# A change to a kernel

A Trainium2 kernel in raw Bass. Each change is traced through the code before it is run; then its result is given, and at the end why.

## The inputs

From the reference program:

~~~python
D_MODEL = 1024
BATCH = 1
SEQ = 512
DEPTH = 1
GRID_W = 64
CTX_LEN = 256
N_BRANCH = 4
MIX_WIDTH = D_MODEL // N_BRANCH
POOL_WINDOWS = (2, 4, 8, 16)
POOL_GROUPS = len(POOL_WINDOWS)
FNET_GROUPS = 4
HYENA_ORDER = 2
HYENA_BANDS = 16
HYENA_POS_DIM = 1 + 2 * HYENA_BANDS
HYENA_FILTER_HIDDEN = 64
HYENA_DECAY_TARGET = 1e-2
HYENA_FAST_DECAY = 0.3
HYENA_SLOW_DECAY = 1.5
HYENA_DECAY_SHIFT = 0.05
SHORT_CONV = 3
NA_HEAD_DIM = 64
NA_HEADS = MIX_WIDTH // NA_HEAD_DIM
NA_WIN_H = 8
NA_WIN_W = 16
FFN_HIDDEN = 2816
EPS = 1e-6
NEG_INF = -1e30
POOL_OFF = 0
FNET_OFF = POOL_OFF + MIX_WIDTH
HYENA_OFF = FNET_OFF + MIX_WIDTH
NA_OFF = HYENA_OFF + 3 * MIX_WIDTH
GATE_OFF = NA_OFF + 3 * MIX_WIDTH
IN_WIDTH = GATE_OFF + N_BRANCH * D_MODEL
N_MIXERS = 2
N_META = 16
FOX_HEADS = 16
FOX_HEAD_DIM = D_MODEL // FOX_HEADS
FOX_Q_BLOCK = 128
HGRN_EXPAND = 128
HGRN_HEADS = D_MODEL // HGRN_EXPAND
HGRN_DK = HGRN_EXPAND
HGRN_DV = D_MODEL // HGRN_HEADS
HGRN_CHUNK = 64
def setup_inputs(seed=0):
    out = dict(first_inputs(seed))
    for name, value in second_inputs(seed + 1).items():
        if name != "x":
            out[name + "_2"] = value
    return out
def setup_inputs(seed=0):
    import zlib
    import numpy as np
    out = dict(_drawn_inputs(seed))
    spreads = {}
    factors = {'ctx': 3.453,
     'b_mod': 4.329,
     'norm1_g': 8.0,
     'norm2_g': 7.646,
     'pool_scale': 8.0,
     'hyena_conv_b': 8.0,
     'hyena_filt_w1': 5.405,
     'hyena_filt_b1': 8.0,
     'hyena_filt_w2': 5.805,
     'hyena_filt_b2': 8.0,
     'hyena_filt_w3': 5.415,
     'hyena_filt_b3': 8.0,
     'hyena_freq': 8.0,
     'na_rpb': 8.0,
     'ffn_conv_b': 8.0,
     'attn_norm_2': 8.0,
     'ffn_norm_2': 3.906,
     'final_norm_2': 2.888,
     'fox_q_norm_2': 8.0,
     'fox_k_norm_2': 8.0}
    for name, (base, spread) in spreads.items():
        noise = np.random.default_rng([zlib.crc32(name.encode()), seed]).standard_normal(out[name].shape)
        drawn = base * np.exp(spread * noise) if base else spread * noise
        out[name] = jnp.asarray(drawn.astype(out[name].dtype))
    for name, factor in factors.items():
        out[name] = (out[name] * factor).astype(out[name].dtype)
    return out
~~~

## The kernel

This version passes the check below. Parts that the changes do not touch are left out, as marked.

~~~python
import math
import numpy as np
import concourse.bass as bass
from concourse import mybir
from concourse.alu_op_type import AluOpType as ALU
F32 = mybir.dt.float32
F32R = mybir.dt.float32r
ACT = mybir.ActivationFunctionType
AX = mybir.AxisListType
L = 512
NT = 528
D = 1024
# ... lines 13 to 34 left out
class Queue:
    def __init__(self, sem):
        self.sem, self.items, self.last = sem, [], None
    def put(self, fn, after=(), chain=True, sem=None, amount=1):
        waits = [t for t in after if t is not None]
        if chain and self.last is not None:
            waits.append(self.last)
        for t in waits:
            t.used = True
        tok = Tok(fn, waits, sem or self.sem, amount)
        self.items.append(tok)
        self.last = tok
        return tok
# ... lines 48 to 65 left out
def build(nc, A, out):
    U8 = 1024
    base = (nc.sbuf_base + 31) // 32 * 32
    def sbt(name, shape, dt, off):
        return nc.alloc_sbuf_tensor_at(name, shape, dt, offset=base + off)
    PS = nc.alloc_psum_tensor("PS", [128, 4096], F32)
    def bank(b, n=512, p0=0, p1=128, off=0):
        return PS[p0:p1, b * 512 + off:b * 512 + off + n]
    def sem(name):
        return nc.alloc_semaphore(name)
    PE, V, S, G, SP = (Queue(sem(n)) for n in ("s_pe", "s_dve", "s_act", "s_pool", "s_sp"))
    def mm(o, l, r, start, stop, after=()):
        NPE[0] += 2 if l.dtype == F32 else 1
        return PE.put(lambda e: e.matmul(o, l, r, start=start, stop=stop), after, chain=False)
    def tr(o, i, ident, after=()):
        NPE[0] += 1
        return PE.put(lambda e: e.transpose(o, i, ident), after, chain=False)
    def act(o, i, f, after=(), bias=None, scale=1.0, accum=None):
        kw = {} if bias is None else {"bias": bias}
        if accum is not None:
            kw["accum_out"] = accum
        return S.put(lambda e: e.activation(o, i, f, scale=scale, **kw), after)
    def tt(o, a, b, op, after=(), q=None):
        return (q or V).put(lambda e: e.tensor_tensor(o, a, b, op), after)
    def ts(o, a, s1, s2, op0, op1=None, after=(), q=None):
        if op1 is None:
            return (q or V).put(lambda e: e.tensor_scalar(o, a, s1, None, op0), after)
        return (q or V).put(lambda e: e.tensor_scalar(o, a, s1, s2, op0, op1), after)
    def stt(o, a, s, b, op0, op1, after=()):
        return V.put(lambda e: e.scalar_tensor_tensor(o, a, s, b, op0, op1), after)
    def cp(o, a, after=(), q=None):
        return (q or V).put(lambda e: e.tensor_copy(o, a), after)
    def rcp(o, a, after=()):
        return V.put(lambda e: e.reciprocal(o, a), after)
    def rmax(o, a, after=(), negate=False):
        return V.put(lambda e: e.tensor_reduce(o, a, AX.X, ALU.max, negate=negate), after)
    def memset(q, o, v, after=()):
        return q.put(lambda e: e.memset(o, v), after)
    nload = [0]
    def load(dst, src, after=(), q=None):
        nload[0] += 1
        s = sem(f"ld{nload[0]}")
        return (q or SP).put(lambda e: e.dma_start(dst, src), after, chain=False, sem=s, amount=16)
    VT = sbt("VT", [128, NV], F32, 0)
    ID = sbt("ID", [128, 128], F32, 1024 + 128)
    ONE = sbt("ONE", [128, 128], F32, 1664)
# ... lines 112 to 114 left out
    CACT = sbt("CACT", [128, 16], F32, 4096)
    CTMP = sbt("CTMP", [128, 16], F32, 4160)
    RST = sbt("RST", [128, 528], F32, 4224)
    FIX = 6400
    assert NV * 4 <= 1152
    WS = sbt("WS", [128, 3, 2048], F32, FIX)
    WH = sbt("WH", [128, 2, 2048], F32R, FIX + 24 * U8)
    WL = sbt("WL", [128, 2, 2048], F32R, FIX + 40 * U8)
    XO = FIX + 56 * U8
    XH = sbt("XH", [128, 8, NT], F32R, XO)
    XL = sbt("XL", [128, 8, NT], F32R, XO + 16896)
    SQ = sbt("SQ", [128, 8, NT], F32, XO + 16896)
    ZO = XO + 33792
    HH = sbt("HH", [128, 22, L], F32R, ZO)
    HL = sbt("HL", [128, 22, L], F32R, ZO + 45056)
    X = sbt("X", [128, 8, L], F32, ZO + 90112)
    TO = ZO + 90112 + 16384
    T = [sbt(f"T{i}", [128, L], F32, TO + 2048 * i) for i in range(3)]
    assert base + TO + 3 * 2048 <= nc.sbuf_usable_end, (base + TO + 6144, nc.sbuf_usable_end)
    def vec(name, i=0, p0=0, p1=128):
        c = VOFF[name] + i
        return VT[p0:p1, c:c + 1]
    A1, AC, A2, AF, QG, MOD1 = 0, 8, 16, 24, 32, 40
    t_vec = load(VT[:, :], A["vecs"])
    t_id = load(ID[:, :], A["ident"])
    t_mask = load(MASK[:, :], A["causal"])
    t_one = memset(G, ONE[:, :], 1.0)
# ... lines 142 to 147 left out
    f_in = A["fox_w_in"].rearrange("(k p) n -> p k n", p=128)
# ... lines 149 to 152 left out
    def cols(w, c, n, raw=False, k0=0, k1=8):
        chunks.append((raw, k1 - k0, n, [(0, w[:, k0:k1, c:c + n])]))
    for i in range(8):
        cols(w_mod, 256 * i, 256, raw=True)
    for i in range(8):
        cols(w_in, 256 * i, 256)
    for dd in range(4):
        for b in range(4):
            cols(w_in, 2048 + b * 1024 + dd * 256, 256)
        cols(w_br, dd * 256, 256)
    for i in range(4):
        cols(w_out, 256 * i, 256)
    for f in range(22):
        chunks.append((False, 8, 256, [(0, w_up[:, :, 128 * f:128 * f + 128]),
                                       (128, w_up[:, :, 2816 + 128 * f:2816 + 128 * f + 128])]))
# ... lines 168 to 176 stand in the diff
        chunks.append((False, 8, 256, [(0, u_in[:, :, 128 * f:128 * f + 128]),
                                       (128, u_in[:, :, 2816 + 128 * f:2816 + 128 * f + 128])]))
    for m in range(8):
        for h in range(2):
            cols(u_out, 128 * m, 128, k0=11 * h, k1=11 * h + 11)
    s_ws = [[sem(f"s_ws{i}_{j}") for j in range(2)] for i in range(3)]
    class Stream:
        def __init__(self):
            self.at = -1
            self.loaded = 0
            self.split = 0
            self.landed = {}
            self.left = {}
            self.conv = {}
            self.nconv = 0
            self.done = {}
            self.place = {}
            self.hold = False
            self.at_done = False
        def resume(self):
            self.hold = False
            self.done[self.nconv - 1] = self.done[self.nconv - 2] = PE.last
            self.at_done = True
        def loads(self):
            while self.loaded < len(chunks):
# ... lines 202 to 204 left out
                raw, nk, n, parts = chunks[j]
                after = self.left[j - 3] if j >= 3 else []
                view = WS[:, j % 3, 0:nk * n].rearrange("p (k n) -> p k n", k=nk)
                toks = []
                for x, (c, src) in enumerate(parts):
                    w = src.shape[2]
                    dst = view[:, :, c:c + w]
                    toks.append(SP.put(lambda e, dst=dst, src=src: e.dma_start(dst, src), after, chain=False,
# ... lines 213 to 215 left out
        def convert(self, j):
            raw, nk, n, parts = chunks[j]
# ... lines 218 to 222 left out
            size = nk * n
            src = WS[:, j % 3, 0:size]
            h = act(WH[:, q % 2, 0:size], src, ACT.Copy, after=[*self.landed[j], old])
            lo = tt(WL[:, q % 2, 0:size], src, WH[:, q % 2, 0:size].bitcast(F32), ALU.subtract, after=[h, old])
# ... lines 227 to 229 left out
        def next(self):
            if self.at >= 0:
                if self.at_done:
                    self.at_done = False
                elif self.at in self.conv:
                    self.done[self.conv[self.at][2]] = PE.last
                elif self.at not in self.left:
                    self.left[self.at] = [PE.last]
            self.at += 1
            j = self.at
            self.loads()
            self.convert(j)
            if j + 1 in self.landed and not self.hold:
                self.convert(j + 1)
            self.loads()
            raw, nk, n, parts = chunks[j]
            if raw:
                v = WS[:, j % 3, 0:nk * n].rearrange("p (k n) -> p k n", k=nk)
                return v, None, self.landed[j]
            s = self.place[j]
            vh = WH[:, s, 0:nk * n].rearrange("p (k n) -> p k n", k=nk)
            vl = WL[:, s, 0:nk * n].rearrange("p (k n) -> p k n", k=nk)
            return vh, vl, [self.conv[j][0], self.conv[j][1]]
    W = Stream()
    free = {b: [] for b in range(8)}
    t_rst = [None]
    ring = [0]
    def take(b):
        r = free[b]
        free[b] = []
        return r
    def nextbank(banks=(0, 1, 2)):
        ring[0] += 1
        return banks[ring[0] % len(banks)]
    def prod(o, terms, after=(), first=True, last=True):
        n = len(terms)
        for i, (lh, ll, rh, rl) in enumerate(terms):
            t = mm(o, lh, rh, first and i == 0, False, after if i == 0 else ())
            t = mm(o, lh, rl, False, False)
            t = mm(o, ll, rh, False, last and i == n - 1)
        return t
    def prod32(o, terms, after=()):
# ... lines 272 to 275 left out
    def split(hi, lo, full, after=()):
# ... lines 277 to 279 left out
    class Stats:
        def __init__(self, n, tiles=T):
            self.tiles = tiles
            self.n, self.k, self.free = n, 0, [None, None]
            self.blocks = [(x, min(128, n - x)) for x in range(0, n, 128)]
            self.started = False
        def to_banks(self, tile, t, last):
            fr = [] if self.started else [b for i in range(len(self.blocks)) for b in take(3 + i)]
            for i, (x, w) in enumerate(self.blocks):
                u = mm(bank(3 + i, 1, p1=w), tile[:, x:x + w], ONE[:, 0:1], not self.started, last,
                       [t, t_one, *fr] if i == 0 else ())
            self.started = True
            return u
        def add(self, src, after, direct=False):
            k, n, acc = self.k, self.n, self.tiles[2]
            self.k += 1
            if k == 0:
                self.acc = act(acc[:, 0:n], src, ACT.Square, after=[*after, *t_t, V.last])
                return
            sq = self.tiles[k % 2][:, 0:n]
            s = act(sq, src, ACT.Square, after=[*after, *t_t, self.free[k % 2], *([V.last] if k < 3 else [])])
            if direct:
                self.free[k % 2] = self.to_banks(sq, s, False)
            else:
                self.acc = self.free[k % 2] = tt(acc[:, 0:n], acc[:, 0:n], sq, ALU.add, after=[s, self.acc])
        def end(self, stat):
            blocks = self.blocks
            nb, w = len(blocks), blocks[0][1]
            t = self.to_banks(self.tiles[2], self.acc, True)
            t_t[:] = [t]
            sums = PS[0:w, 1536:1536 + 512 * nb].rearrange("p (i c) -> p i c", c=512)[:, :, 0]
            s = act(stat[0:w, 0:nb], sums, ACT.Sqrt, after=[t, t_eps], bias=SM[0:w, 255:256], scale=1.0 / D)
            for i in range(nb):
                free[3 + i] = [s]
            r = rcp(stat[0:w, 0:nb], stat[0:w, 0:nb], after=[s])
            b = 3
            fr = take(b)
            for i, (x, w) in enumerate(blocks):
                v = ts(RST[0:w, x:x + w], ID[0:w, 0:w], stat[0:w, i:i + 1], None, ALU.mult, after=[t_id, t_rst[0]])
                t = mm(bank(b, w, off=x), ONE[0:w, :], RST[0:w, x:x + w], True, True, [v, *fr])
            t_rst[0] = t
            return b, t
    t_t = []
    def rms_stats(after, src, n, stat, direct=()):
        st = Stats(n)
        for k in range(8):
            st.add(src(k), after[k], k in direct)
        return st.end(stat)
    def rms_apply(st, src, n, c0, scales, shifts, dst, sq, ready=(), full=False):
        b, t = st
        rinv = b if isinstance(b, bass.AP) else bank(b, n)
        toks = []
        late = None
        for k in range(8):
            cell = dst(k) if full else sq[:, k, c0:c0 + n]
            v = stt(cell, src(k), scales(k), rinv, ALU.mult, ALU.mult, after=[t, *ready])
            if full:
                toks.append([v])
                continue
            hi, lo = dst(k)
            if shifts is None:
                h = act(hi, cell, ACT.Copy, after=[v, *ready])
                now = lambda hi=hi, lo=lo, h=h, cell=cell: toks.append(
                    [h, tt(lo, cell, hi.bitcast(F32), ALU.subtract, after=[h])])
            else:
                h = act(hi, cell, ACT.Identity, after=[v, *ready], bias=shifts(k))
                now = lambda hi=hi, lo=lo, h=h, cell=cell, k=k: toks.append(
                    [h, stt(lo, cell, shifts(k), hi.bitcast(F32), ALU.add, ALU.subtract, after=[h])])
            if late:
                late()
            late = now
        if not isinstance(b, bass.AP):
            free[b] = [v]
        if late:
            late()
        return toks
# ... lines 356 to 377 left out
    def modchunk(i):
        w, _, ready = W.next()
        b = MODB - i % 2
        fr = take(b)
# ... lines 382 to 425 left out
    def zone(name, shape, dt, k):
        return sbt(name, shape, dt, ZO + int(k * U8))
# ... lines 428 to 441 left out
    FAB = zone("FAB", [128, 2, L], F32, 81)
    FN = zone("FN", [128, 2, 256], F32, 85)
    l_ft = load(FT[:, :], A["feats"])
    l_w1 = load(FW1[:, :], A["filt_w1"])
    l_w2 = load(FW2[:, :], A["filt_w2"])
    l_w3 = load(FW3[:, :], A["filt_w3"])
    l_fd = load(FD[:, :, :], A["decay"].rearrange("(k p) n -> p k n", p=128))
    W.loads()
    xsrc = A["xT"].rearrange("(k p) n -> p k n", p=128)
    one_row = memset(G, FS1[64:65, :], 1.0)
    l_x = load(X[:, :, :], xsrc, W.landed[1], q=G)
    l_fc = load(FC[:, :, :], A["dft"].rearrange("(k p) n -> p k n", p=128), W.landed[2], q=G)
    def sine(o, pre, bname, after, busy=()):
        a = ts(FA[:, :], pre, vec(bname, 0, 0, 64), vec("f_freq", 0, 0, 64), ALU.add, ALU.mult,
               after=[*after, *busy, t_vec])
        ts(FK[:, :], FA[:, :], 1.0 / TWO_PI, MAGIC, ALU.mult, ALU.add)
        ts(FK[:, :], FK[:, :], -MAGIC, None, ALU.add)
        for c in (C1, C2, C3):
            stt(FA[:, :], FK[:, :], -c, FA[:, :], ALU.mult, ALU.add)
        c = ts(FA[:, :], FA[:, :], 3.1415925, -3.1415925, ALU.min, ALU.max)
        s = act(o, FA[:, :], ACT.Sin, after=[c])
        return a, s
    t = mm(bank(3, p1=64), FW1[:, :], FT[:, :], True, True, [l_ft, l_w1])
    _, s1 = sine(FS1[0:64, :], bank(3, p1=64), "f_b1", [t])
    r = modchunk(0)
    r2 = modchunk(1)
    r()
    xk = lambda k: X[:, k, :]
    t = mm(bank(4, p1=64), FW2[:, :], FS1[0:64, :], True, True, [s1, l_w2])
    _, s2 = sine(FS1[0:64, :], bank(4, p1=64), "f_b2", [t], [s1])
    free[3] = free[4] = [s2]
    r = modchunk(2)
    r2()
# ... lines 475 to 486 stand in the diff
            t = mm(bank(b), FS1[:, 128 * p:128 * p + 128], FW3[:, 512 * o:512 * o + 512], True, True,
                   [s2, one_row, l_w3, *take(b)])
            hv = FH[:, p, o, :]
            v = tt(hv.rearrange("p (d c) -> p d c", d=2), bank(b).rearrange("p (d c) -> p d c", d=2),
                   FD[:, p, :].unsqueeze(1).broadcast_to([128, 2, 256]), ALU.mult, after=[t, l_fd])
# ... lines 492 to 498 stand in the diff
        for o in range(2):
# ... lines 500 to 508 stand in the diff
        c = stt(FN[:, o, :], FN[:, o, :], EPS, bank(absb[o], 256, off=256), ALU.add, ALU.add)
        c = rcp(FN[:, o, :], FN[:, o, :])
        free[absb[o]] = [c]
    mark("modulation of the first norm")
    CTX = zone("CTX", [128, 8, 256], F32, 16)
    g1 = VOFF["norm1_g"]
    for j, col in ((0, A1), (1, AC)):
        v = ts(SM[:, col:col + 8], MT[:, 8:16, j], 1.0, None, ALU.add)
        v = tt(SM[:, col:col + 8], SM[:, col:col + 8], VT[:, g1:g1 + 8], ALU.mult)
    t_a1 = v
    def scal(col):
        return lambda k: SM[:, col + k:col + k + 1]
    def vecs(name):
        return lambda k: vec(name, k)
    def modcol(part, j=0):
        return lambda k: MT[:, 8 * part + k, j:j + 1]
    def xdst(c0, n):
        return lambda k: (XH[:, k, c0:c0 + n], XL[:, k, c0:c0 + n])
    xn = rms_apply(xst, xk, L, 0, scal(A1), modcol(0), xdst(0, L), SQ, [t_a1])
# ... lines 528 to 534 stand in the diff
            free[b] = [v]
    t_filter = v
    t_fpe = t
    l_ctx = load(CTX[:, :, :], A["ctxT"].rearrange("(k p) n -> p k n", p=128), after=[t_fpe], q=G)
# ... lines 539 to 548 stand in the diff
    def terms_t(w, wl, tok, XX=(XH, XL)):
        return [(XX[0][:, k, tok[0]:tok[1]], XX[1][:, k, tok[0]:tok[1]], w[:, k, :], wl[:, k, :])
                for k in range(8)]
    def flat(x):
        return [t for y in x for t in y]
    mark("projections")
    YH = zone("YH", [128, 8, L], F32R, 72)
    YL = zone("YL", [128, 8, L], F32R, 88)
    PU = zone("PU", [128, 2, NT], F32, 47.75)
    FU = zone("FU", [128, 2, L], F32, 43.75)
    HV = zone("HV", [128, 6, L], F32, 52)
    Q1 = zone("Q1", [128, 2, L], F32, 64)
    K1 = zone("K1", [128, 2, L], F32, 68)
    V1 = zone("V1", [128, 4, 256], F32, 20)
    KC = zone("KC", [128, 2, 256], F32, 16)
    VC = zone("VC", [128, 2, 256], F32, 18)
    m1 = memset(G, PU[:, :, 0:8], 0.0, [t_filter, t_fpe])
    m2 = memset(G, PU[:, :, 520:528], 0.0)
    def conv3(dst, src, w, bias, after):
# ... lines 568 to 573 stand in the diff
        if i < 7:
            if i == 0:
                bb = [nextbank(), nextbank()]
                tf = prodk([bank(b) for b in bb], [terms(w, wl, 128 * m) for m in range(2)],
                           [*ready, *take(bb[0]), *take(bb[1])], xn)
            for m in range(2):
                if i == 0:
                    b, t = bb[m], tf
                else:
                    b = nextbank()
                    t = prod(bank(b), terms(w, wl, 128 * m), [*ready, *flat(xn), *take(b)])
# ... lines 585 to 591 stand in the diff
                                            vec("conv_b", c), [t, t_fpe])
                elif i == 5:
                    pj["q", m] = v = act(Q1[:, m, :], bank(b), ACT.Copy, [t], scale=0.125)
                else:
                    pj["k", m] = v = act(K1[:, m, :], bank(b), ACT.Copy, [t])
                free[b] = [v]
            if i == 6:
                for m in range(2):
                    b = nextbank()
                    t = prod(bank(b, 256), terms(w, wl, 128 * m, tok=(0, 256), XX=(HCH, HCL)),
                             [*ready, *flat(cn), *take(b)])
                    pj["kc", m] = v = act(KC[:, m, :], bank(b, 256), ACT.Copy, [t])
                    free[b] = [v]
        else:
            for c in range(4):
                b = nextbank()
                t = prod(bank(b, 256), terms_t(w, wl, (128 * c, 128 * c + 128)), [*ready, *take(b)])
                pj["v", c] = v = act(V1[:, c, :], bank(b, 256), ACT.Copy, [t])
                free[b] = [v]
            for c in range(2):
                b = nextbank()
                t = prod(bank(b, 256), terms_t(w, wl, (128 * c, 128 * c + 128), XX=(HCH, HCL)), [*take(b)])
# ... lines 614 to 630 stand in the diff
        fr = take(b)
        for fb in range(2):
            t = mm(bank(b, 256, off=256 * fb), FU[:, fb, 128 * tb:128 * tb + 128], CC[:, :], True, True,
                   [l_cc, pj["fnet", 0], pj["fnet", 1], *fr])
        ab[tb] = v = cp(AB[:, tb, :, :].rearrange("p f n -> p (f n)"), bank(b), [t, pj["fnet", 1]])
        free[b] = [v]
    ysplit = {}
    for fb in range(2):
        b = nextbank()
        t = prod32(bank(b), [(AB[:, tb, fb, 128 * x:128 * x + 128], CLS[:, tb, 512 * x:512 * x + 512])
                             for tb in range(4) for x in range(2)], [l_cls, ab[3], *take(b)])
        v = cp(T[0][:, :], bank(b), [t])
        free[b] = [v]
        ysplit["f", fb] = [T, v, t]
        if fb == 0:
            a0 = v
            cpx = cp(T[1][:, :], T[0][:, :], [v])
        else:
            t_fn = t
# ... lines 650 to 663 stand in the diff
        tt(P4[:, m, 2:527], P2[:, m, 1:526], P2[:, m, 3:528], ALU.add)
    tt(P8[:, 4:525], P4[:, 1, 2:523], P4[:, 1, 6:527], ALU.add)
    tt(PR[64:128, 1, :], P8[64:128, 4:516], P8[64:128, 12:524], ALU.add)
    cp(PR[0:64, 0, :], P2[0:64, 0, 8:520])
    cp(PR[64:128, 0, :], P4[64:128, 0, 8:520])
    cp(PR[0:64, 1, :], P8[0:64, 8:520])
    tt(PR[:, :, :], PR[:, :, :], CNT[:, :, :], ALU.mult, [l_cnt])
    v = tt(PR[:, :, :], PR[:, :, :], PU[:, :, 8:520], ALU.subtract)
    for m in range(2):
        b = nextbank()
        t = mm(bank(b), PW[:, m, :], PR[:, m, :], True, True, [v, l_pw, *take(b)])
        c = act(T[m][:, :], bank(b), ACT.Copy, [t, *t_fs], scale=vec("pool_scale", m))
# ... lines 676 to 687 stand in the diff
        for g in range(2):
            b = nextbank((3, 4))
            fr = take(b)
            for x in range(4):
                sb_, cb = 2 * g + x // 2, x % 2
                t = tr(bank(b, 128, off=128 * x), zsrc[:, cb, 128 * sb_:128 * sb_ + 128], ID[:, :],
                       [*zt_tok, t_id, *fr, *t_ps])
            v = cp(ZT[:, 2 * g:2 * g + 2, :].rearrange("p s c -> p (s c)"), bank(b), [t, t_ps[0]])
            free[b] = [v]
        t_zt = v
        for j in range(4):
            b = nextbank()
            fr = take(b)
            for kind in range(2):
                for s_ in range(4):
                    t = mm(bank(b, 256, off=256 * kind), DM[:, s_, 512 * kind + 128 * j:512 * kind + 128 * j + 128],
                           ZT[:, s_, :], s_ == 0, s_ == 3, [l_dm, t_zt, *fr])
            a = act(ZS[:, j, :], bank(b), ACT.Copy, [t, t_fs[1], t_ps[1]])
# ... lines 706 to 709 left out
            tt(YP[:, j, 0:256], zc, kc, ALU.mult, [a])
            tt(tp, zs, ks, ALU.mult)
            tt(YP[:, j, 0:256], YP[:, j, 0:256], tp, ALU.subtract)
            tt(YP[:, j, 256:512], zc, ks, ALU.mult)
            tt(tp, zs, kc, ALU.mult)
            t_yp = tt(YP[:, j, 256:512], YP[:, j, 256:512], tp, ALU.add)
        for cb in range(2):
            b = nextbank((5, 6))
            t = prod32(bank(b), [(YP[:, j, 256 * x + 128 * cb:256 * x + 128 * cb + 128],
                                  DM[:, j, 512 * x:512 * x + 512]) for j in range(4) for x in range(2)],
                       [t_yp, *take(b)])
            v = stt(Z1[:, cb, :] if n == 0 else T[cb][:, :], zsrc[:, cb, :], vec("skip", 2 * n + cb), bank(b),
                    ALU.mult, ALU.add, [t, t_ps[0]])
            free[b] = [v]
            if n == 0:
                v = tt(Z1[:, cb, :], Z1[:, cb, :], HV[:, 2 + cb, :], ALU.mult)
            else:
                v = tt(T[cb][:, :], T[cb][:, :], HV[:, 4 + cb, :], ALU.mult)
# ... lines 728 to 785 left out
        fr = [*take(b), *take(b + 1), pj["q", h // 2], pj["k", h // 2], pj["kc", h // 2]]
# ... lines 787 to 796 left out
        free[b] = [c]
# ... lines 798 to 800 left out
        fr = [*take(2), *take(3), p]
# ... lines 802 to 806 left out
        free[2] = free[3] = [s]
# ... lines 808 to 812 left out
        fr = [ready, *take(b), *[pj["v", c] for c in range(4)], pj["vc", 1]]
# ... lines 814 to 840 left out
    for dd in range(4):
        g = GT[dd % 2]
        tg = {}
        for b4 in range(4):
            w, wl, ready = W.next()
# ... lines 846 to 853 left out
        w, wl, ready = W.next()
# ... lines 855 to 873 left out
    MRMS = sbt("MRMS", [128, 16], F32, ZO + 112 * U8 + 192)
    sm = Stats(16, MSQ)
    for k in range(8):
        sm.add(META[:, k, :], [l_meta])
    l_x2 = load(X[:, :, :], xsrc, [t_br], G)
    mark("output projection, residual")
    st = Stats(L)
    for i in range(4):
        w, wl, ready = W.next()
        for m in range(2):
            b = nextbank(allb)
            k = 2 * i + m
            t = prod(bank(b), terms(w, wl, 128 * m, XX=(MGH, MGL)), [*ready, *mg, *take(b)])
            v = stt(X[:, k, :], bank(b), modcol(2)(k), X[:, k, :], ALU.mult, ALU.add, [t, l_x2])
            free[b] = [v]
            st.add(X[:, k, :], [v])
        if i == 0:
            b, t = sm.end(ST)
            t_mrms = cp(MRMS[:, :], bank(b, 16), [t])
            free[b] = [t_mrms]
    t_xfree = PE.last
    mark("norm2")
    xn = rms_apply(st.end(ST), xk, L, 0, scal(A2), modcol(3), xdst(0, L), SQ, [t_a2, t_br])
    def ffn_up(xn, c0, conv):
        out = []
        for f in range(22):
            w, wl, ready = W.next()
            bs = [nextbank(allb), nextbank(allb)]
            ts_ = []
            tm = [terms(w, wl, 128 * m, tok=(c0, c0 + L)) for m in range(2)]
            if f == 0:
                ts_ = [prodk([bank(b) for b in bs], tm, [*ready, *take(bs[0]), *take(bs[1])], xn)] * 2
            for m in range(2 if f else 0):
                ts_.append(prod(bank(bs[m]), tm[m], [*ready, *flat(xn), *take(bs[m])]))
            f1 = T[1 + f % 2][:, :]
            if conv:
                c = conv3(T[0][:, :], bank(bs[1]), [vec("fconv_w", 22 * x + f) for x in range(3)],
                          vec("fconv_b", f), [ts_[1], *out[-4:]])
                s = act(f1, T[0][:, :], ACT.Silu, [c, *out[-4:]])
                v = tt(f1, f1, bank(bs[0]), ALU.mult, [s, ts_[0]])
                free[bs[1]] = [c]
                free[bs[0]] = [v]
            else:
                s = act(f1, bank(bs[0]), ACT.Silu, [ts_[0], *out[-4:]])
                v = tt(f1, f1, bank(bs[1]), ALU.mult, [s, ts_[1]])
                free[bs[0]] = [s]
                free[bs[1]] = [v]
            out += split(HH[:, f, :], HL[:, f, :], f1, [v])
        return out
    def ffn_down(hid, gate, after):
        st = Stats(L)
        for k in range(8):
            b = nextbank(allb)
# ... lines 927 to 933 stand in the diff
            else:
                v = stt(X[:, k, :], bank(b), gate(k), X[:, k, :], ALU.mult, ALU.add, [t])
            free[b] = [v]
            st.add(X[:, k, :], [v])
        return st
    mark("up1")
    hid = ffn_up(xn, 0, True)
    t_upe = PE.last
    mark("down1")
    mk = lambda k: META[:, k, :]
    meta = rms_apply((MRMS[:, :], t_mrms), mk, 16, 0, vecs("attn_g"), None, xdst(0, 16), SQ, [t_upe])
    st = ffn_down(hid, modcol(5), [])
    mark("norms3")
    h1 = rms_apply(st.end(ST), xk, L, 16, vecs("final_g"), None, xk, SQ, full=True)
    xn = rms_apply(rms_stats(h1, xk, L, ST, (1, 3, 5)), xk, L, 16, vecs("attn_g"), None, xdst(16, L), SQ)
    mark("forgetting attention")
    QT = zone("QT", [128, 8, L], F32, 0)
    KT = zone("KT", [128, 8, NT], F32, 16)
    VH = zone("VH", [128, 5, 1024], F32R, 32.5)
    VL = zone("VL", [128, 5, 1024], F32R, 52.5)
    FG = [zone(f"FG{m}", [128, L], F32, 72.5 + 2 * m) for m in range(7)] + [T[0]]
    SQQ = [zone(f"SQQ{i}", [128, NT], F32, 33 + 2.25 * i) for i in range(2)]
    SQH = zone("SQH", [128, 2, NT], F32R, 37.5)
    SQL = zone("SQL", [128, 2, NT], F32R, 42)
    E2 = zone("E2", [16, 8, 128], F32, 72.5)
    E2R = zone("E2R", [16, 8, 128], F32R, 72.5)
    KQ = zone("KQ", [16, NT], F32, 76.5)
    KQH = zone("KQH", [16, NT], F32R, 78.75)
    KQL = zone("KQL", [16, NT], F32R, 81)
    E16 = zone("E16", [128, 8, 16], F32, 83.25)
    E16R = zone("E16R", [128, 8, 16], F32R, 83.25)
    CT = sbt("CT", [16, NT], F32, TO + 2048)
    CQ = sbt("CQ", [128, 4, 16], F32, TO + 4224)
    BT = sbt("BT", [128, 4, 4], F32, TO + 4480)
    t_dn = PE.last
    l_e16 = load(E16[:, :, :], A["e16"], [t_dn], G)
    l_e2 = load(E2[:, :, :], A["e2"], [t_dn], G)
    qg = ts(SM[:, QG:QG + 1], vec("q_g"), 0.125, None, ALU.mult)
    t_e16 = act(E16R[:, :, :], E16[:, :, :], ACT.Copy, [l_e16])
    t_e2 = act(E2R[:, :, :], E2[:, :, :], ACT.Copy, [l_e2])
    def headsum(m, src, n, t, pieces):
        s = act(SQQ[m % 2][:, 0:n], src, ACT.Square, [t, sq_free[m % 2]])
        h = act(SQH[:, m % 2, 0:n], SQQ[m % 2][:, 0:n], ACT.Copy, [t_dn])
        l = tt(SQL[:, m % 2, 0:n], SQQ[m % 2][:, 0:n], SQH[:, m % 2, 0:n].bitcast(F32), ALU.subtract,
               [h, sq_free[m % 2], t_dn])
        def products(fr):
            for o, a, e in pieces:
                mm(o, E16R[:, m, :], SQH[:, m % 2, a:e], m == 0, False, [l, t_e16, *fr])
                tq = mm(o, E16R[:, m, :], SQL[:, m % 2, a:e], False, m == 7)
# ... lines 983 to 1013 left out
    for i in range(4):
        w, wl, ready = W.next()
        for m in range(2):
            mb = 2 * i + m
            if mb == 0:
                bb = [nextbank((0, 1, 2)), nextbank((0, 1, 2))]
                tf = prodk([bank(b) for b in bb], [terms(w, wl, 128 * x, tok=(16, NT)) for x in range(2)],
                           [*ready, *take(bb[0]), *take(bb[1])], xn)
            if i == 0:
                b, t = bb[m], tf
            else:
                b = nextbank((0, 1, 2))
                t = prod(bank(b), terms(w, wl, 128 * m, tok=(16, NT)), [*ready, *flat(xn), *take(b)])
            c = act(QT[:, mb, :], bank(b), ACT.Copy, [t, t_dn])
            if pend:
                pend.pop()()
            s, p_ = headsum(mb, bank(b), L, t, [(bank(7, p1=16), 0, L)])
            free[b] = [s]
            pend.append(lambda p_=p_: p_(take(7)))
    last_q = pend
    pend = []
    for i in range(4):
        w, wl, ready = W.next()
        for m in range(2):
# ... lines 1038 to 1040 left out
            t = prod(PS[:, 512 * b + 496:512 * b + 512], terms(w, wl, 128 * m, tok=(0, 16)), [*ready, *flat(meta), *fr])
            t = prod(bank(b + 1), terms(w, wl, 128 * m, tok=(16, NT)))
            if mb == 0:
                s, rq = headrms(bank(7, p1=16), last_q.pop()(), L)
# ... lines 1045 to 1048 left out
            full = PS[:, 512 * b + 496:512 * b + 1024]
            c = act(KT[:, mb, :], full, ACT.Copy, [t, t_dn])
            if pend:
                pend.pop()()
            s, p_ = headsum(mb, full, NT, t, [(PS[0:16, 512 * 6 + 496:512 * 7], 0, 16), (bank(7, p1=16), 16, NT)])
            free[b] = free[b + 1] = [s]
            pend.append(lambda p_=p_: p_([*take(6), *take(7)]))
    mark("fox v,g,f")
    tv = []
    for i in range(4):
        w, wl, ready = W.next()
        for c in range(5):
            n = 128 if c < 4 else 16
            tok = (16 + 128 * c, 144 + 128 * c) if c < 4 else (0, 16)
            b = nextbank((0, 1, 2, 3))
            t = prod(bank(b, 256, p1=n), terms_t(w, wl, tok), [*ready, *take(b)])
            if i == 0 and c == 0:
                s, rk = headrms(PS[0:16, 512 * 6 + 496:512 * 8], pend.pop()(), NT)
                free[6] = free[7] = [s]
            elif 5 * i + c in range(3, 11):
                tkn = headnorm(KT, rk, vec("k_g"), NT, 5 * i + c - 3)
            h = act(VH[0:n, c, 256 * i:256 * i + 256], bank(b, 256, p1=n), ACT.Copy, [t])
# ... lines 1071 to 1076 stand in the diff
        if i == 3:
            W.hold = True
        for m in range(2):
            b = nextbank((0, 1, 2, 3))
            t = prod(bank(b), terms(w, wl, 128 * m, tok=(16, NT)), [*ready, *take(b)])
# ... lines 1082 to 1092 stand in the diff
    NM = [room(f"NM{i}", [128, 1344], F32, 8.25 + 5.25 * i) for i in range(2)]
    NCK = [room(f"NCK{i}", [128, NT], F32, (18.75, 29)[i]) for i in range(2)]
# ... lines 1095 to 1124 stand in the diff
    l_nck, t_nm, t_score, t_ttr, t_exp, t_p, t_tr, t_pt, t_pv, conv = {}, {}, {}, {}, {}, {}, {}, {}, {}, {}
    t_xo = []
    t_pm = {}
    def fx_bias(h):
        src = CT[h:h + 1, :].unsqueeze(1).broadcast_to([1, 128, NT])
        l_nck[h] = l = load(NCK[h % 2][:, :], src, [t_ct, t_last_proj, t_nm.get(4 * h - 5)])
        for i in range(4):
            w = 144 + 128 * i
            o = NM[h % 2]
            g = ts(o[:, U0[i]:U0[i] + w], NCK[h % 2][:, 0:w], CQ[:, i, h:h + 1], None, ALU.add,
                   after=[l, t_cq, t_ttr.get(4 * (h - 2) + i), t_last_proj], q=G)
            d = o[:, U0[i] + w - 128:U0[i] + w]
            t_nm[4 * h + i] = tt(d, d, MASK[:, :], ALU.add, [t_mask], q=G)
    def fx_split(m, x):
        src, n = (KT[:, m, :], NT) if x else (QT[:, m, :], L)
        hi, lo = (KS if x else QS)[m % 2], (KO if x else QO)[:, m, :]
        conv[m, x] = split(hi[:, 0:n], lo, src, [t_last_proj, tqn, tkn, t_score.get(8 * (m - 2) + 7)])
    def fx_scores(n):
# ... lines 1143 to 1147 left out
        off = 248 if i == 3 else 0
        pieces = [(0, 264), (264, 528)] if i == 3 else [(0, w)]
        fr = [*take(b), *(take(2) if i == 3 else ()), *conv[m, 0], *conv[m, 1]]
        ql, qh = QO[a0:a1, m, 128 * i:128 * i + 128], QS[m % 2][a0:a1, 128 * i:128 * i + 128]
        for x, y in pieces:
            o = PS[:, 512 * b + off + x:512 * b + off + y]
            mm(o, qh, KS[m % 2][a0:a1, x:y], True, False, fr)
            mm(o, qh, KO[a0:a1, m, x:y], False, False)
            t = mm(o, ql, KS[m % 2][a0:a1, x:y], False, True)
        t_score[n] = t
    def fx_max(n):
# ... lines 1159 to 1161 left out
        src, nm, tile = PS[:, o:o + w], NM[h % 2][:, U0[i]:U0[i] + w], FTP[n % 4]
        acc = BT[:, n % 4, 0:1]
        t_ttr[n] = v = V.put(lambda e: e.tensor_tensor_reduce(tile[:, 0:w], src, nm, -1.0, 3.0e38, ALU.add, ALU.min,
# ... lines 1165 to 1168 left out
    def fx_exp(n):
        w = 144 + 128 * units[n][1]
        tile = FTP[n % 4]
        t_exp[n] = act(tile[:, 0:w], tile[:, 0:w], ACT.Exp, [t_ttr[n]], bias=BT[:, n % 4, 0:1], scale=-1.0,
# ... lines 1173 to 1182 left out
        fr = [*take(3 + n % 2), *(take(5) if i == 0 else ()), t_p[n]]
# ... lines 1184 to 1222 left out
        free[b] = [v]
# ... lines 1224 to 1259 left out
    st = Stats(L)
    for i in range(4):
        w, wl, ready = W.next()
# ... lines 1263 to 1271 left out
    xn = rms_apply(st.end(ST), xk, L, 16, vecs("ffn_g"), None, xdst(16, L), SQ, [t_fo])
    mark("up2")
    hid = ffn_up(xn, 16, False)
    t_up2 = PE.last
    mark("down2")
    st = ffn_down(hid, None, [])
# ... lines 1278 to 1288 left out
    end = [(t.sem, t.value) for t in outs]
# ... lines 1290 to 1307 left out
def constants():
# ... lines 1309 to 1314 left out
    dct4 = np.concatenate([np.cos(ang), np.sin(ang)], 1)
    a = 2 * np.pi * np.outer(s, s) / L
    nrm = 1.0 / math.sqrt(L * 64)
    four_l = np.concatenate([np.cos(a) * nrm, -np.sin(a) * nrm], 1)
# ... lines 1319 to 1321 left out
    four_c = np.concatenate([np.block([[np.cos(b), z], [z, np.cos(b)]]), np.block([[np.sin(b), z], [z, np.sin(b)]])], 1)
# ... lines 1323 to 1354 left out
def pack(x):
    A = {}
    vecs = np.zeros((128, NV), np.float32)
    def put(name, a):
        vecs[:a.shape[0], VOFF[name]:VOFF[name] + a.shape[1]] = a
    def cols(a):
        return a.reshape(-1, 128).T
# ... lines 1362 to 1423 left out
~~~

## The check

Each version is built for the chip and then run in the instruction-level simulator with its race detector on. The run must end, and the outputs must be finite and agree with the reference within bounds. A version can fail by a data race, a semaphore race, a deadlock, NaN or inf, wrong values, a read of memory that it has not written, or a refusal by the build. The simulator fills memory that was never written with NaN and refuses most reads of bytes that still belong to an earlier tile. The race detector takes semaphore waits and drains, with what follows from them, as order. Queue order serves between TensorE's matmuls and transposes, except in the row-tile case below; on another engine it does not order a compute instruction's write after an earlier compute instruction's read, whatever the distance. It also counts as data races, when nothing orders them, two engines on one PSUM bank and 32-partition quadrant, reads included; two matmuls from different row tiles of one tiling mode into one bank and quadrant; and two Pool instructions in which different Q7 cores both read or both write the same 16 partitions, the cores being counted from each operand's start partition. A wait on an engine's compute instruction covers its earlier compute instructions. Most reads of SBUF or PSUM bytes last written under another tensor's name are refused, padding included.

## Change 1, to the kernel above

~~~diff
--- before.py
+++ after.py
@@ -168,9 +168,11 @@
     for m in range(8):
         for h in range(2):
             cols(w_dn, 128 * m, 128, k0=11 * h, k1=11 * h + 11)
-    for i in range(16):
+    for i in range(12):
         cols(f_in, 256 * i, 256)
     cols(f_in, 4096, 16)
+    for i in range(12, 16):
+        cols(f_in, 256 * i, 256)
     for i in range(4):
         cols(f_out, 256 * i, 256)
     for f in range(22):
@@ -475,12 +477,13 @@
     r2 = modchunk(3)
     r()
     ST = SM[:, 240:252]
-    r2()
-    r2 = None
-    xst = rms_stats([[l_x]] * 8, xk, L, ST)
+    xst = Stats(L)
+    for k in range(8):
+        xst.add(X[:, k, :], [l_x])
     absb = [4, 5]
     tabs = [None, None]
     hs = {}
+    sabs = [None, None]
     for p in range(4):
         for o in range(2):
             b = nextbank()
@@ -492,7 +495,7 @@
             free[b] = [v]
             i = (2 * p + o) % 2
             s = act(FAB[:, i, :], hv, ACT.Abs, after=[v, tabs[i]])
-            tabs[i] = mm(bank(absb[o]), ONE[:, :], FAB[:, i, :], p == 0, p == 3, [s, t_one, *take(absb[o])])
+            sabs[o] = s
             hs[p, o] = v
         if p == 0:
             memset(V, FH[0:1, 0, :, 256:512], 0.0, after=[s])
@@ -500,9 +503,12 @@
             hf, hb = FH[:, p, o, 0:256], FH[:, p, o, 256:512]
             tt(FP[:, p, 256 * o:256 * o + 256], hf, hb, ALU.add)
             hm = tt(FM[:, p, 256 * o:256 * o + 256], hf, hb, ALU.subtract)
-        if r2:
-            r2()
+        r2()
+        if p == 0:
+            xst = xst.end(ST)
         r2 = modchunk(4 + p)
+        for o in range(2):
+            tabs[o] = mm(bank(absb[o]), ONE[:, :], FAB[:, o, :], p == 0, p == 3, [sabs[o], t_one, *take(absb[o])])
     r2()
     for o in range(2):
         c = cp(FN[:, o, :], bank(absb[o], 256), after=tabs)
@@ -528,7 +534,7 @@
     FNF = FN[:, :, :].rearrange("p o c -> p (o c)")
     for j in range(4):
         for kind, (src, dst) in enumerate(((FP, KR), (FM, KI))):
-            b = nextbank((0, 1, 2))
+            b = nextbank((0, 1, 2, 4, 5, 6, 7))
             t = prod32(bank(b), [(FC[:, s_, 512 * kind + 128 * j:512 * kind + 128 * j + 128], src[:, s_, :])
                                  for s_ in range(4)], [l_fc, hm, *take(b)])
             v = stt(dst[:, j, :], bank(b), 1.0 / 512.0, FNF, ALU.mult, ALU.mult, after=[t])
@@ -539,10 +545,6 @@
     HCH = zone("HCH", [128, 8, 256], F32R, 24)
     HCL = zone("HCL", [128, 8, 256], F32R, 32)
     SQC = zone("SQC", [128, 8, 256], F32, 72)
-    def ctxnorm():
-        st = rms_stats([[l_ctx]] * 8, lambda k: CTX[:, k, :], 256, ST)
-        return rms_apply(st, lambda k: CTX[:, k, :], 256, 0, scal(AC), modcol(0, 1),
-                         lambda k: (HCH[:, k, :], HCL[:, k, :]), SQC, [t_a1, t_fpe])
     def terms(w, wl, c, n=128, tok=(0, L), XX=(XH, XL), nk=8, k0=0):
         return [(w[:, k, c:c + n], wl[:, k, c:c + n], XX[0][:, k0 + k, tok[0]:tok[1]],
                  XX[1][:, k0 + k, tok[0]:tok[1]]) for k in range(nk)]
@@ -568,6 +570,14 @@
         a = act(dst, src, ACT.Identity, after=after, bias=bias, scale=w[1])
         stt(dst[:, 1:L], src[:, 0:L - 1], w[0], dst[:, 1:L], ALU.mult, ALU.add, [a])
         return stt(dst[:, 0:L - 1], src[:, 1:L], w[2], dst[:, 0:L - 1], ALU.mult, ALU.add)
+    CLS = zone("CLS", [128, 4, 1024], F32, 88)
+    CC = zone("CC", [128, 256], F32, 110.25)
+    AB = zone("AB", [128, 4, 2, 256], F32, 80)
+    l_cls = load(CLS[:, :, :], A["four_l"].rearrange("(k p) n -> p k n", p=128), [*flat(xn), V.last, S.last], G)
+    l_cc = load(CC[:, :], A["four_c"], [*flat(xn), V.last, S.last], G)
+    CNT = zone("CNT", [128, 2, L], F32, 72)
+    PW = zone("PW", [128, 2, 128], F32, 111.25)
+    l_pw = load(PW[:, :, :], A["pool_wd"], [V.last, S.last], G)
     pj = {}
     for i in range(8):
         w, wl, ready = W.next()
@@ -585,7 +595,7 @@
                 if i == 0:
                     pj["pool", m] = v = cp(PU[:, m, 8:520], bank(b), [t, m2])
                 elif i == 1:
-                    pj["fnet", m] = v = act(FU[:, m, :], bank(b), ACT.Copy, [t, t_z])
+                    pj["fnet", m] = v = act(FU[:, m, :], bank(b), ACT.Copy, [t])
                 elif i < 5:
                     c = 2 * (i - 2) + m
                     pj["hy", c] = v = conv3(HV[:, c, :], bank(b), [vec("conv_w", 6 * x + c) for x in range(3)],
@@ -614,17 +624,19 @@
                 pj["vc", c] = v = act(VC[:, c, :], bank(b, 256), ACT.Copy, [t])
                 free[b] = [v]
         if i == 0:
-            cn = ctxnorm()
-            t_z = cn[-1][-1]
+            cstat = Stats(256)
+            for k in range(8):
+                cstat.add(CTX[:, k, :], [l_ctx])
+        if i == 2:
+            cn = rms_apply(cstat.end(ST), lambda k: CTX[:, k, :], 256, 0, scal(AC), modcol(0, 1),
+                           lambda k: (HCH[:, k, :], HCL[:, k, :]), SQC, [t_a1, t_fpe])
+            l_cnt = load(CNT[:, :, :], A["inv_cnt"], flat(cn), G)
     t_pe_proj = PE.last
+    DM = zone("DM", [128, 4, 1024], F32, 24)
+    l_dm = load(DM[:, :, :], A["dct4"].rearrange("(k p) n -> p k n", p=128), [t_pe_proj], G)
     def half(m):
         return 64 * (m % 2), 64 * (m % 2) + 64
     mark("fourier mixer")
-    CLS = zone("CLS", [128, 4, 1024], F32, 24)
-    CC = zone("CC", [128, 256], F32, 110.25)
-    AB = zone("AB", [128, 4, 2, 256], F32, 88)
-    l_cls = load(CLS[:, :, :], A["four_l"].rearrange("(k p) n -> p k n", p=128), [t_pe_proj], G)
-    l_cc = load(CC[:, :], A["four_c"], [t_pe_proj], G)
     ab = {}
     for tb in range(4):
         b = nextbank()
@@ -650,14 +662,10 @@
     split(YH[:, 2, :], YL[:, 2, :], T[1][:, :], [cpx, t_fn])
     t_fs = split(YH[:, 3, :], YL[:, 3, :], T[0][:, :], [v, t_fn])
     mark("pooling mixer")
-    P2 = zone("P2", [128, 2, NT], F32, 24)
-    P4 = zone("P4", [128, 2, NT], F32, 28.5)
-    P8 = zone("P8", [128, NT], F32, 33)
-    PR = zone("PR", [128, 2, L], F32, 36)
-    CNT = zone("CNT", [128, 2, L], F32, 96)
-    PW = zone("PW", [128, 2, 128], F32, 111.25)
-    l_cnt = load(CNT[:, :, :], A["inv_cnt"], [t_pe_proj], G)
-    l_pw = load(PW[:, :, :], A["pool_wd"], [t_pe_proj], G)
+    P2 = zone("P2", [128, 2, NT], F32, 80)
+    P4 = zone("P4", [128, 2, NT], F32, 84.125)
+    P8 = zone("P8", [128, NT], F32, 96)
+    PR = zone("PR", [128, 2, L], F32, 98.5)
     for m in range(2):
         v = tt(P2[:, m, 1:528], PU[:, m, 0:527], PU[:, m, 1:528], ALU.add, [pj["pool", 0], pj["pool", 1], t_fn, m2])
     for m in range(2):
@@ -676,12 +684,10 @@
         free[b] = [c]
         t_ps = split(YH[:, m, :], YL[:, m, :], T[m][:, :], [c, t_fn])
     mark("hyena mixer")
-    DM = zone("DM", [128, 4, 1024], F32, 24)
     ZT = zone("ZT", [128, 4, 256], F32, 43.75)
     ZS = zone("ZS", [128, 4, L], F32, 80)
     YP = zone("YP", [128, 4, L], F32, 96)
     Z1 = zone("Z1", [128, 2, L], F32, 48)
-    l_dm = load(DM[:, :, :], A["dct4"].rearrange("(k p) n -> p k n", p=128), [t, t_fn], G)
     zsrc = HV[:, 0:2, :]
     zt_tok = [pj["hy", 5]]
     for n in range(2):
@@ -927,7 +933,7 @@
             fr = take(b)
             for h in range(2):
                 w, wl, ready = W.next()
-                t = prod(bank(b), terms(w, wl, 0, XX=(HH, HL), nk=11, k0=11 * h), [*ready, *hid, *fr],
+                t = prod(bank(b), terms(w, wl, 0, XX=(HH, HL), nk=11, k0=11 * h), [*ready, *hid[:44 * h + 44], *fr],
                          first=h == 0, last=h == 1)
             if gate is None:
                 v = tt(X[:, k, :], X[:, k, :], bank(b), ALU.add, [t])
@@ -1071,6 +1077,23 @@
             tv.append(tt(VL[0:n, c, 256 * i:256 * i + 256], bank(b, 256, p1=n),
                          VH[0:n, c, 256 * i:256 * i + 256].bitcast(F32), ALU.subtract, [h]))
             free[b] = [tv[-1]]
+    FB = sbt("FB", [16, NT], F32, TO + 6144)
+    FE = zone("FE", [16, NT], F32, 82)
+    FO = zone("FO", [16, NT], F32, 84.25)
+    w, wl, ready = W.next()
+    fr = [*take(4), *take(5)]
+    t = prod(PS[0:16, 512 * 4 + 496:512 * 5], terms(w, wl, 0, n=16, tok=(0, 16)), [*ready, *fr])
+    t = prod(bank(5, p1=16), terms(w, wl, 0, n=16, tok=(16, NT)))
+    ffull = PS[0:16, 512 * 4 + 496:512 * 6]
+    v = ts(FB[:, :], ffull, vec("fox_b", 0, 0, 16), None, ALU.add, after=[t])
+    free[4] = free[5] = [v]
+    s = act(FE[:, :], FB[:, :], ACT.Abs, [v])
+    s = act(FE[:, :], FE[:, :], ACT.Exp, scale=-1.0)
+    s = act(FE[:, :], FE[:, :], ACT.Ln, bias=ONE[0:16, 0:1])
+    v = stt(FB[:, :], FB[:, :], 0.0, FE[:, :], ALU.min, ALU.subtract, [s])
+    v = memset(V, FO[:, :], 1.0, [t])
+    v = V.put(lambda e: e.tensor_tensor_scan(CT[:, :], FO[:, :], FB[:, :], 0.0, ALU.mult, ALU.add))
+    t_scan = v
     tgt = []
     for i in range(4):
         w, wl, ready = W.next()
@@ -1082,11 +1105,14 @@
             s = act(FG[2 * i + m][:, :], bank(b), ACT.Sigmoid, [t, V.last])
             free[b] = [s]
             tgt.append(s)
-    w, wl, ready = W.next()
-    fr = [*take(4), *take(5)]
-    t = prod(PS[0:16, 512 * 4 + 496:512 * 5], terms(w, wl, 0, n=16, tok=(0, 16)), [*ready, *fr])
-    t = prod(bank(5, p1=16), terms(w, wl, 0, n=16, tok=(16, NT)))
-    t_last_proj = t
+        if i == 1:
+            fr = take(0)
+            for i in range(4):
+                t = tr(bank(0, 16, off=16 * i), CT[:, 16 + 128 * i:144 + 128 * i], ID[0:16, 0:16], [t_scan, *fr])
+            t_cq = cp(CQ[:, :, :].rearrange("p i h -> p (i h)"), bank(0, 64), [t])
+            free[0] = [t_cq]
+            t_ct = ts(CT[:, :], CT[:, :], -1.0, None, ALU.mult)
+    t_last_proj = PE.last
     def room(name, shape, dt, k):
         return sbt(name, shape, dt, XO + int(k * U8))
     KS = [room(f"KS{i}", [128, NT], F32R, 2.0625 * i) for i in range(2)]
@@ -1095,30 +1121,12 @@
     FTP = [room(f"FTP{i}", [128, NT], F32, 20.8125 + 2.0625 * i) for i in range(3)]
     FTP.append(sbt("FTP3", [128, NT], F32, TO + 6144))
     TF = room("TF", [128, L], F32, 27)
-    FB = room("FB", [16, NT], F32, 20.8125)
-    FE = room("FE", [16, NT], F32, 22.875)
-    FO = room("FO", [16, NT], F32, 24.9375)
     WO = (FIX + 24 * U8, FIX + 40 * U8)
     PT = [[sbt(f"PT{g}{j}", [128, 1920], F32R, WO[j] + 6656 * g) for j in range(2)] for g in range(2)]
     PM = [room(f"PM{j}", [16, L], F32R, 4.125 + 2 * j) for j in range(2)]
     QS = [sbt(f"QS{i}", [128, L], F32R, WO[i] + 14 * U8) for i in range(2)]
     QO = zone("QO", [128, 8, L], F32R, 0)
     KO = zone("KO", [128, 8, NT], F32R, 16)
-    ffull = PS[0:16, 512 * 4 + 496:512 * 6]
-    v = ts(FB[:, :], ffull, vec("fox_b", 0, 0, 16), None, ALU.add, after=[t])
-    free[4] = free[5] = [v]
-    s = act(FE[:, :], FB[:, :], ACT.Abs, [v])
-    s = act(FE[:, :], FE[:, :], ACT.Exp, scale=-1.0)
-    s = act(FE[:, :], FE[:, :], ACT.Ln, bias=ONE[0:16, 0:1])
-    v = stt(FB[:, :], FB[:, :], 0.0, FE[:, :], ALU.min, ALU.subtract, [s])
-    v = memset(V, FO[:, :], 1.0, [t])
-    v = V.put(lambda e: e.tensor_tensor_scan(CT[:, :], FO[:, :], FB[:, :], 0.0, ALU.mult, ALU.add))
-    fr = take(0)
-    for i in range(4):
-        t = tr(bank(0, 16, off=16 * i), CT[:, 16 + 128 * i:144 + 128 * i], ID[0:16, 0:16], [v, *fr])
-    t_cq = cp(CQ[:, :, :].rearrange("p i h -> p (i h)"), bank(0, 64), [t])
-    free[0] = [t_cq]
-    t_ct = ts(CT[:, :], CT[:, :], -1.0, None, ALU.mult)
     mark("fox attn")
     units = [(h, i) for h in range(16) for i in range(4)]
     U0 = [0, 144, 416, 816]
~~~

### Trace

1. The hunks in order.
- Chunk list: the 16-column `f_in` chunk moves from after the four gate chunks to before them. The next chunk after gate 3 becomes the first of `f_out`.
- Filter phase: `xst` becomes a `Stats` whose `end` runs at p == 0 (banks 3..6). The abs matmuls (banks 4, 5) move to the end of each p, fed by `sabs`.
- Filter spectrum: `nextbank` over 0,1,2,4,5,6,7.
- `ctxnorm` is removed; its sums are taken at i == 0, the rest at i == 2.
- CLS at zone 88, CC, CNT at 72, PW and DM at 24 are placed and loaded earlier, and AB at 80 is placed earlier. `t_z` leaves the FU write.
- P2, P4, P8, PR move to 80, 84.125, 96, 98.5.
- `ffn_down`: `hid[:44 * h + 44]`.
- Forget gate: FB at TO + 6144, FE at 82, FO at 84.25; projection, softplus and scan before the gates. Transposes into bank 0, CQ and the negation of CT after gate i == 1. `t_last_proj = PE.last`.

2. Do banks 4 and 5 mix statistics with abs sums? At p == 0, `xst.end(ST)` takes 3..6, and its Sqrt sets `free[3 + i] = [s]`. Only then do the abs matmuls run with `*take(absb[o])`, so each starts after the Sqrt read. At p == 1..3 they accumulate with start false; the printed allocations there use banks 0..2, MODB and MODB - 1. Bank 3 holds rinv until `rms_apply`. The definition of MODB is left out.

3. FAB: i = (2p+o)%2 = o. Each Abs waits `tabs[i]` from the previous p; for p = 0 that is None. The matmul waits `sabs[o]`. At p = 3 both totals end, and `cp(... after=tabs)` reads them. Ordered. The spectrum's banks 4, 5 carry `[c]`, and bank 3 is not in the tuple.

4. CLS at 88..104 lies exactly on X (90112 = 88 KiB). X's last readers are the stt's of `rms_apply` on V. The load waits `flat(xn), V.last, S.last`. V.last is the last filter stt, which waits for the PE product before it, so PE readers are covered too. The wait closes that reuse. PW carries the same V.last and S.last.

5. FU without `t_z`: the write on S waits t at i == 1. That product waits `ready`, whose V conversion was queued at i == 0, behind every filter stt on the chained V queue. The earlier filter readers are therefore finished. Context sums use T, which the intervening conv3 does not touch; at i == 2 the banks are 3 and 4. CNT (72..76) lands on SQC after `flat(cn)`, which holds both its readers. DM (24..40) lands on HCH/HCL after `t_pe_proj`.

6. Pooling: P2 is 4224 B, 80..84.125; P4 84.125..88.25; P8 96..98.0625; PR 98.5..102.5. They cover AB and CLS, whose last PE reader is `t_fn`, and the first P2 add waits `t_fn`. YL[2], YL[3] are 92..96, outside them. CNT lies on YH[0], YH[1], written only after `c`, which follows the PR matmul. YP over PR comes after `t_ps`, and ZS over P2 waits `t_ps[1]`. No overlap is left open here.

7. `hid`: 22 splits of two tokens give 44, so `hid[:44]` at h = 0 is the whole list. No wait is lost.

8. Forget gate buffers: FE (82..84.0625) covers parts of KQL and E16R, read by PE in `headnorm` and `headsum`. FE is first written after v, which waits t, a later PE product; PE finishes in order. FG[4..6] (80.5..86.5) are written later with `V.last`, behind the scan. The inner `for i` after gate 1 changes i only at the end of the body, and the outer iterator resets it. Transposes wait `t_scan` and `take(0)`; `t_ct` follows `t_cq`, which waits for the transposes. Fine.

9. Does the weight stream still fit the attention buffers? Let g be gate 3's chunk. The loop does `w, wl, ready = W.next()` and only then `if i == 3: W.hold = True`. Inside that next(), `if j + 1 in self.landed and not self.hold: self.convert(j + 1)` runs with hold False. Formerly g + 1 was the f chunk, used before attention; the next() for f then ran with hold True and converted nothing further. Now g + 1 is `f_out` chunk 0, used only after attention.

10. Has it landed? `loads()` waits for `left[j - 3]`, that is chunk g - 2, converted well before. The load-loop condition at 202-204 is left out, but the three WS slots and the lookahead by one call for landing; nothing printed holds it back. Chunk g + 1 is thus converted into WH/WL slot q % 2, 2048 words (8192 B): bytes 0..8191 or 8192..16383.

11. Who writes those bytes next? PT[g][j] sits at WO[j] + 6656*g, 7680 B long: PT0 at 0..7679, PT1 at 6656..14335. QS sits at 14336..16383. `WO = (FIX + 24 * U8, FIX + 40 * U8)` are the bases of WH and WL. Slot 0 is overwritten by PT0, slot 1 by PT1 and QS, whichever slot q gives. `fx_split` writes QS after `t_last_proj`, later than the conversion; the gate 3 act also waited `V.last`, the `lo` conversion, so the two writes are ordered rather than racing.

12. Does `resume()` redo the conversion? It clears hold, sets `done[nconv-1]` and `done[nconv-2]`, and sets `at_done`. It does not delete `conv[g+1]` or `place[g+1]`. The next next() advances at to g + 1 and calls convert again. The guard at 218-222 is left out, but each chunk is passed to convert twice in normal flow (as j + 1, then as j), with one entry in `conv` and `place` used for it, so an already converted chunk must be skipped. next() then returns WH/WL of `self.place[j]`, and the first `f_out` product reads those bytes as weights.

13. The remaining room: FB at TO + 6144 uses the same 2112 bytes as FTP3, so the space total does not grow. FTP3 is written in attention, after FB's readers on V.

14. Weighing: the early filter, context and pooling moves close. The certain fault is `f_out` chunk 0, converted before hold takes effect and then overwritten by PT and QS. The first output-projection matmul reads WH bytes last written under the name PT or QS, which the check refuses before wrong values can be compared. The forecast is a refused read of another tensor's data; wrong values is the second possibility, and the unseen convert guard is the main doubt.

Verdict before the run: it reads memory that it has not written, or goes out of bounds (chance of passing: 12 in 100).

### Result

The version read memory that it had not written, or went out of bounds.

~~~text
RuntimeError: Attempt to read data for sbuf tensor WH_59 (id: 16) accessed memory that's potentially conflicting with
  - PT10_178 (line 70, 
~~~

## Trying a fix

Step 9 found the fault. The message's WH_59 is the high half of the first `f_out` chunk, and PT10_178 is `PT[1][0]`, at WO[0] + 6656; the message is cut there. A repair must set `W.hold` before gate 3's `W.next()`, so that chunk is converted only after `resume()`.

~~~diff
--- before.py
+++ after.py
@@ -1097,7 +1097,7 @@
     tgt = []
     for i in range(4):
-        w, wl, ready = W.next()
         if i == 3:
             W.hold = True
+        w, wl, ready = W.next()
         for m in range(2):
             b = nextbank((0, 1, 2, 3))
~~~

Gate 3's own chunk was converted by gate 2's call, so the held call only returns it. After `resume()`, the next conversion finds `done[nconv - 2]` at the end of attention and writes WH and WL afresh. No space or bank changes. Loading still passes, as `left` of gate 3 likely exists by then. The remaining risk is a second fault in the moved filter, pooling or forget-gate buffers, some of whose neighbours are left out. Chance of passing: 84 in 100.

The patched version passed the check.

The run confirms the cure: the first `f_out` chunk is no longer converted early. The patched version was not run on a chip. `WH_59` is the tensor `WH`, which holds the high halves of both slots; the message does not name the chunk. "Must" is too strong: putting the 16-column chunk and its projection back after the gates would also keep that chunk from being converted early. "Only returns it" is false: `next()` also calls `self.loads()`. Where `resume()` is called and how `convert` reads `done` stand on left-out lines, so that part of the try was inferred.

## Why change 1 failed

The deciding rule, from the check, is that most reads of bytes last written under another tensor's name are refused. Before the change, the small `f_in` chunk stood between the last gate and `f_out`, and its own `next()` ran with hold already set. By the code, a chip would be harmed too (not run), since bytes written for attention would serve as weights.

The trace in hindsight. The forecast was right, and by the real cause. Step 9 decided it, with steps 11 and 12 carrying the early conversion to the overwritten read.

Step 11 is incomplete in "Slot 0 is overwritten by PT0": `PT[1][j]` starts at 6656, so it covers bytes 6656 to 8191 of slot 0 as well. The slot 1 half is correct, and the printed lists put 87 non-raw chunks before this one, which points to slot 1 as the likely place.

Step 10 rested on the load condition and step 12 on the guard in `convert`, both left out. The message supports both inferences: the chunk was converted early and was not converted again. Step 2 left MODB open; the pass of the patched version, which keeps that banking, found no fault there. No second fault showed.

To carry over. When a chunk is moved in a weight stream that prepares one chunk ahead, find which chunk now follows the last one before the buffers are lent out, and check that it is not converted into bytes that are lent out and overwritten before it is read; here the hold flag has to be set before the call that would convert it.
